# A change to a kernel

A Trainium2 kernel in Tile for eight cores. Each change is traced through the code before it is run; then its result is given, and at the end why.

## The inputs

From the reference program:

~~~python
D_MODEL = 1024
BATCH = 1
SEQ = 128
DEPTH = 2
DEC_BATCH = 1
DEC_SEQ = 1024
PAST_LEN = 128
GRID_W = 64
HEAD_DIM = 64
N_ATT_HEADS = 4
ATT_WIDTH = N_ATT_HEADS * 2 * HEAD_DIM
N_FOURIER_GROUPS = 4
FOURIER_GROUP_DIM = 64
FOURIER_WIDTH = N_FOURIER_GROUPS * FOURIER_GROUP_DIM
N_GMLP_HEADS = 4
GMLP_HEAD_DIM = 64
GMLP_WIDTH = N_GMLP_HEADS * GMLP_HEAD_DIM
CHUNK = 128
MIX_WIDTH = ATT_WIDTH + FOURIER_WIDTH + GMLP_WIDTH
IN_WIDTH = 4 * ATT_WIDTH + 2 * FOURIER_WIDTH + 3 * GMLP_WIDTH
ROPE_THETA = 10000.0
DEEPNORM_ALPHA = (2.0 * DEPTH) ** 0.25
DEEPNORM_BETA = (8.0 * DEPTH) ** -0.25
LN_EPS = 1e-5
RMS_EPS = 1e-5
BLOCK_Q = 128
kernel_name = 'hybrid_diffattn_fnet_gmlp_flow_step'
_drawn_inputs = setup_float32
def setup_float32(seed: int = 0) -> dict:
    key = jax.random.key(0)
    ks = jax.random.split(key, 20)
    f32 = jnp.float32
    def nrm(k, shape, s):
        return jax.random.normal(k, shape, f32) * s
    return {
        'x_prompt': nrm(ks[0], (BATCH, SEQ, D_MODEL), 1.0),
        'x_sample': nrm(ks[1], (DEC_BATCH, DEC_SEQ, D_MODEL), 1.0),
        'c': nrm(ks[2], (DEC_BATCH, D_MODEL), 1.0),
        'cache_k': nrm(ks[3], (DEC_BATCH, DEPTH, N_ATT_HEADS, PAST_LEN, 2 * HEAD_DIM), 1.0),
        'cache_v': nrm(ks[4], (DEC_BATCH, DEPTH, N_ATT_HEADS, PAST_LEN, 2 * HEAD_DIM), 1.0),
        'c_ctx': nrm(ks[5], (D_MODEL,), 1.0),
        'w_ada': nrm(ks[6], (DEPTH, D_MODEL, 3 * D_MODEL), D_MODEL ** -0.5),
        'b_ada': nrm(ks[7], (DEPTH, 3 * D_MODEL), 0.02),
        'w_in': nrm(ks[8], (DEPTH, D_MODEL, IN_WIDTH), D_MODEL ** -0.5),
        'w_out': nrm(ks[9], (DEPTH, MIX_WIDTH, D_MODEL), DEEPNORM_BETA * MIX_WIDTH ** -0.5),
        'lam_q1': nrm(ks[10], (DEPTH, HEAD_DIM), 0.1),
        'lam_k1': nrm(ks[11], (DEPTH, HEAD_DIM), 0.1),
        'lam_q2': nrm(ks[12], (DEPTH, HEAD_DIM), 0.1),
        'lam_k2': nrm(ks[13], (DEPTH, HEAD_DIM), 0.1),
        'subln_w': 1.0 + nrm(ks[14], (DEPTH, 2 * HEAD_DIM), 0.02),
        'fourier_w': nrm(ks[15], (DEPTH, N_FOURIER_GROUPS, FOURIER_GROUP_DIM, FOURIER_GROUP_DIM), FOURIER_GROUP_DIM ** -0.5),
        'gmlp_ws': nrm(ks[16], (DEPTH, N_GMLP_HEADS, CHUNK, CHUNK), CHUNK ** -0.5),
        'gmlp_bs': nrm(ks[17], (DEPTH, N_GMLP_HEADS, CHUNK), 0.02),
        'ln_g': 1.0 + nrm(ks[18], (DEPTH, D_MODEL), 0.02),
        'ln_b': nrm(ks[19], (DEPTH, D_MODEL), 0.02),
    }
def setup_float32(seed=0):
    import zlib
    import numpy as np
    out = dict(_drawn_inputs(seed))
    spreads = {}
    factors = {'cache_k': 6.319,
     'cache_v': 5.984,
     'lam_q1': 8.0,
     'lam_k1': 8.0,
     'lam_q2': 5.034,
     'lam_k2': 4.164,
     'subln_w': 8.0,
     'gmlp_bs': 8.0}
    for name, (base, spread) in spreads.items():
        noise = np.random.default_rng([zlib.crc32(name.encode()), seed]).standard_normal(out[name].shape)
        drawn = base * np.exp(spread * noise) if base else spread * noise
        out[name] = __import__('jax').numpy.asarray(drawn.astype(out[name].dtype))
    for name, factor in factors.items():
        out[name] = (out[name] * factor).astype(out[name].dtype)
    return out
def setup_inputs():
    return {k: jnp.asarray(v).astype(jnp.bfloat16) for k, v in setup_float32(0).items()}
~~~

## The kernel

This version passes the check below. Parts that the changes do not touch are left out, as marked.

~~~python
import math
import numpy as np
import ml_dtypes
import concourse.bass as bass
from concourse import mybir
BF = mybir.dt.bfloat16
F32 = mybir.dt.float32
I32 = mybir.dt.int32
ALU = mybir.AluOpType
ACTF = mybir.ActivationFunctionType
AX = mybir.AxisListType
G8 = [list(range(8))]
# ... lines 13 to 23 left out
def _consts():
# ... lines 25 to 37 left out
    for r in range(8):
# ... lines 39 to 41 left out
        a = pos * inv[d % 16][:, None]
        sign = np.where((d % 32) < 16, -1.0, 1.0)[:, None]
        per[r, :, 0:128] = np.cos(a)
        per[r, :, 128:256] = np.sin(a) * sign
        nc_ = r * 16 + np.arange(16)
        ac = 2 * np.pi * ((p[:, None] * nc_[None, :]) % 128) / 128
        per[r, :, 256:272] = np.cos(ac) / math.sqrt(128)
        per[r, :, 272:288] = -np.sin(ac) / math.sqrt(128)
        for j in range(8):
            l = j * 128 + p
            al = 2 * np.pi * ((l[:, None] * n[None, :]) % 1024) / 1024
# ... lines 53 to 79 stand in the diff
        for k in self.owner.pop(id(tile))[0]:
            self.bank[k] = self.cur
    def start(self, ready, after, since):
        ts = [self.ev.get(a) if not isinstance(a, float) else a for a in after]
        return None if None in ts else max([ready if since is None else since] + ts)
    def find(self, kind, t0):
        if kind == "S":
            c = [(max(self.bank[k] for k in ks), ks) for ks in self.GROUPS.values() if all(self.bank[k] is not None for k in ks)]
            return min(c, default=None)
        c = [(max(self.bank[k], t0), (k,)) for k in ("z0", "z1") if self.bank[k] is not None]
        want = [self.start(r[2], r[3][1], r[3][2]) for r in self.streams if r[3][0] == "S"]
        if all(w is None or w > t0 + 2.5 for w in want):
            c += [(max(t, t0), (k,)) for k, t in self.bank.items() if k[0] == "S" and t is not None]
        return min(c, default=None)
# ... lines 94 to 100 stand in the diff
                ks = None
                if kind:
                    f = self.find(kind, t0)
                    if f is None:
                        continue
                    t0, ks = max(t0, f[0]), f[1]
                for e, d in alts.items():
                    b = max(t0, self.t[e])
# ... lines 109 to 119 stand in the diff
            r = e
            if ks:
                r = self.make(ks[0][:2] if len(ks) == 3 else ks[0])
                for k in ks:
                    self.bank[k] = None
                self.owner[id(r)] = (ks, r)
            try:
                st[3] = st[0].send(r)
            except StopIteration:
                self.streams.remove(st)
def kernel(tc, ins, outs):
    nc = tc.nc
    V, S, T, P, Y = nc.vector, nc.scalar, nc.tensor, nc.gpsimd, nc.sync
# ... lines 133 to 135 left out
    with tc.sbuf_pool(name="w", bufs=1) as W, tc.sbuf_pool(name="a", bufs=1) as A, \
# ... lines 137 to 140 left out
        def bank(tag):
# ... lines 142 to 153 left out
        def zt(shape=None, dt=F32):
            turn[0] ^= 1
            return shaped(bank("z%d" % turn[0]), shape or [128, 512], dt)
        def st():
            turn[1] ^= 1
            return bank("S%d" % turn[1])
        Q = Streams(bank)
        ET = mybir.EngineType
        with tc.manual_schedule(engines={ET.PE, ET.Activation, ET.DVE, ET.SP}):
# ... lines 163 to 166 left out
            def ld(out, in_, after=None):
# ... lines 168 to 170 left out
                if after is not None:
                    dep(i, after, "load order")
                chain.append(i)
# ... lines 174 to 189 left out
            def load_win(l, name, c0, n, after=None):
# ... lines 191 to 199 left out
                for k in range(0, 8, 8 * 256 // n):
                    ld(t[:, k:k + 2048 // n, :], src[:, k:k + 2048 // n, :], after)
                win[l][name] = t
            def load_wout(l):
                t = W.tile([128, 8, 1024], BF, name=f"wout{l}", tag="wout")
# ... lines 205 to 232 left out
            def rstd_rows(src, name):
                p = src.shape[0]
                bs = B.tile([p, 2, 6], F32, tag=name + "_b", name=name + "b")
                for i in range(2):
                    V.bn_stats(bs[:, i, :], src[:, 512 * i:512 * i + 512])
                mv = B.tile([p, 2], F32, tag=name + "_m", name=name + "m")
                V.bn_aggr(mv[:], bs[:].rearrange("p a b -> p (a b)"))
# ... lines 240 to 242 left out
            def norm_rows(src, st=None):
                m, rs = st or rstd_rows(src, "ln" + str(src.shape[0]))
                n = B.tile([src.shape[0], 1024], BF, tag="nrm" + str(src.shape[0]), name="nrm")
# ... lines 246 to 251 left out
            def norm_cols(src, out):
# ... lines 253 to 259 left out
                for i, t in enumerate((hi, sq)):
# ... lines 261 to 274 left out
                out.append(t)
# ... lines 276 to 307 left out
            xc = B.tile([128, 8, 16], F32, tag="xc", name="xc", bufs=2)
            S.copy(xc[:], xcp[:])
# ... lines 310 to 316 left out
            load_win(0, "v", 1024, 512, after=m0i)
# ... lines 318 to 323 left out
            for i, n in enumerate(["lam_q1", "lam_k1", "lam_q2", "lam_k2"]):
# ... lines 325 to 345 left out
            def load_lnp(l):
                g_ = W.tile([128, 1024], BF, name=f"gR{l}", tag="gR")
                b_ = W.tile([128, 1024], BF, name=f"bR{l}", tag="bR")
                ld(out=g_[:], in_=ins["ln_g"][l:l + 1, :].to_broadcast([128, 1024]))
                ld(out=b_[:], in_=ins["ln_b"][l:l + 1, :].to_broadcast([128, 1024]))
                return g_, b_
            RL = (("f", 2048), ("m", 2816), ("gf", 2304), ("u", 2560), ("gm", 3072))
# ... lines 353 to 372 left out
                    V.tensor_scalar_add(nlam[:, l:l + 1], nlp[:, l:l + 1], -lam_init[l])
                    V.tensor_scalar_mul(idL[:, l, :], ident, nlam[:, l:l + 1])
                    V.tensor_scalar_mul(subs[:, l:l + 1], v2T[:, 32 + l:33 + l], (1.0 - lam_init[l]) * math.sqrt(128.0))
            v2T = A.tile([128, 34], F32, name="v2T")
            nlam = W.tile([128, 2], F32, name="nlam")
            subs = W.tile([128, 2], F32, name="subs")
            lam_init = [0.8 - 0.6 * math.exp(-0.3 * l) for l in range(2)]
            ckT = W.tile([128, 2, 4, 128], BF, name="ckT")
            wsT = W.tile([128, 2, 4, 128], BF, name="wsT")
            wsTo = W.tile([128, 2, 4, 16], BF, name="wsTo")
            cw = W.tile([128, 2, 2, 2, 128], BF, name="cw")
# ... lines 384 to 390 stand in the diff
                    T.transpose(pp[:, h, :], src[:, h, :], ident)
                (copy or V.tensor_copy)(dst, pp[:])
            qcp = W.tile([128, 4, 32], BF, name="qcp")
            V.memset(qcp[:], 0.0)
            idL = W.tile([128, 2, 128], BF, name="idL")
            qp = W.tile([128, 2, 4, 128], BF, name="qp")
            V.memset(qp[:], 0.0)
            for l in range(2):
                w = win[l]
                lat = l == 1
                mg = modg[l][:].rearrange("p r (j m) -> p (r j) m", m=2)
# ... lines 402 to 428 left out
                s = st()
# ... lines 430 to 450 left out
                s = st()
# ... lines 452 to 459 left out
                s = st()
# ... lines 461 to 498 left out
                s = st()
                rowproj(s[:, 0:256], w["f"], 0, 256)
                rowproj(s[:, 512:768], w["m"], 0, 256)
                for t in range(4):
                    wt = w["f"] if t < 2 else w["m"]
                    ctxproj(s[:, 1024 + 16 * t:1040 + 16 * t], wt, (t % 2) * 128)
                S.copy(pf[:, 0:256], s[:, 0:256])
                V.tensor_copy(pf[:, 256:320], s[:, 1024:1088])
                S.copy(vm[:, 0:4, :].rearrange("p a b -> p (a b)"), s[:, 512:768])
                fall = W.tile([128, 8, 320], BF, name="fall", tag="fall")
                gather(fall[:], pf[:], "f")
                sg = B.tile([128, 8, R], BF, tag="sg", name="sg")
                uT = B.tile([128, 2, R], BF, tag="uT", name="uT")
                mT = B.tile([128, 8, R], BF, tag="mT", name="mT")
# ... lines 513 to 519 stand in the diff
                        z = shaped(z_, [128, 2, R])
                        for t in range(2):
                            proj(z[:, t, :], wt, c0 + t * 128)
                        if a is None:
                            e = yield op(A=.3, V=.36)
                            CP[e](uT[:], z)
                            Q.free(z_)
                            Q.done("u")
                            continue
                        yield op(V=.37)
                        zs = B.tile([128, 2, R], F32, tag={"a": "zsa", "b": "zsb", "c": "ksb", "d": "pk"}[tag], name="zs")
                        V.tensor_scalar_max(zs[:], z, -80.0)
                        Q.free(z_)
                        yield op(A=.34)
                        e = B.tile([128, 2, R], F32, tag={"a": "tha", "b": "thb", "c": "qsb", "d": "pv"}[tag], name="th")
                        S.activation(e[:], zs[:], ACTF.Exp, scale=-1.0)
                        yield op(A=.34)
                        S.activation(e[:], e[:], ACTF.Ln, bias=1.0)
                        yield op(A=.34)
                        S.activation(e[:], e[:], ACTF.Exp, scale=-1.0)
                        g = yield op(V=.38, G=.75)
                        EG[g].tensor_tensor(sg[:, a:a + 2, :], zs[:], e[:], ALU.mult)
                        Q.done(("sg", a))
                probs = {}
                def scores(h, m):
                    s = yield op("S", P=.52, after=["kall"])
                    T.matmul(s[:, 1024:1152], qp[:, m, h, :], ckT[:, l, h, :], start=True, stop=True)
                    for j in range(2):
                        T.matmul(s[:, 512 * j:512 * j + 512], qp[:, m, h, :], kall[:, 4 * j:4 * j + 4, 128 * h:128 * h + 128], start=True, stop=True)
                    yield op(V=1.27)
                    ng = B.tile([128, 1], F32, tag="ls_g", name="ng", bufs=8)
                    V.tensor_reduce(ng[:], s[:, 0:1152], axis=AX.X, op=ALU.max, negate=True)
                    yield op(A=1.2, after=[("aT", 0, j0) for j0 in (0, 5) if h == 3])
                    pe = B.tile([128, 1152], BF, tag="ls_p%d%d" % (h % 3, m), name="pe")
                    sm = B.tile([128, 1], F32, tag="ls_m", name="sm", bufs=8)
                    S.activation(pe[:], s[:, 0:1152], ACTF.Exp, bias=ng[:, 0:1], accum_out=sm[:])
                    probs[h, m] = (pe, sm)
                    Q.free(s)
                    Q.done(("p", h, m))
                def flip(h, aT, j0, n):
                    tp = yield op("z", P=.055 * n)
                    tb = tp.bitcast(BF)
                    for j in range(n):
                        T.transpose(tb[:, 128 * j:128 * j + 128], probs[h, 1][0][:, (j0 + j) * 128:(j0 + j + 1) * 128], ident)
                    e = yield op(A=.055 + .106 * n, V=.065 + .067 * n)
                    CP[e](aT[:, j0:j0 + n, :], tb[:, 0:128 * n].rearrange("p (a b) -> p a b", a=n))
                    Q.free(tp)
                    Q.done(("aT", h, j0))
# ... lines 568 to 587 left out
                def values(h):
                    yield op(V=.0, after=[("p", h, 0), ("p", h, 1)] + [("av", h - 2)] * (h > 1))
                    s0 = probs[h, 0][1]
                    s1_ = probs[h, 1][1]
                    yield op(V=.08)
                    V.reciprocal(s1_[:], s1_[:])
                    yield op(V=.07)
                    V.tensor_scalar(s1_[:], s1_[:], s0[:, 0:1], nlam[:, l:l + 1], ALU.mult, ALU.mult)
                    pa, pb = probs[h, 0][0], probs[h, 1][0]
                    yield op(V=.4)
                    V.tensor_scalar_mul(pb[:], pb[:], s1_[:, 0:1])
                    e = yield op(V=.67, G=3.05)
# ... lines 600 to 606 stand in the diff
                        rhs = vall[:, j, 128 * h:128 * h + 128] if j < 8 else cv[:, l, h, :]
                        T.matmul(o, aT[:, j, :], rhs, start=(j == 0), stop=(j == 8))
                    Q.done(("av", h))
                    rs = yield from rms(o, s0, "lr", 4)
                    yield op(V=.2)
                    osb = B.tile([128, 128], BF, tag="osb", name="osb", bufs=4)
                    V.tensor_scalar_mul(osb[:], o, rs[:, 0:1])
                    Q.free(tp)
                    tp = yield op("z", P=.06, after=[("sg", h // 2 * 2)])
                    ob = tp.bitcast(BF)[:, 0:128]
                    T.transpose(ob, osb[:], ident)
                    yield op(V=.2)
                    V.scalar_tensor_tensor(mT[:, h, 0:128], ob, subs[:, l:l + 1], sg[:, h, 0:128], ALU.mult, ALU.mult)
                    Q.free(tp)
                    Q.done(("mT", h))
# ... lines 622 to 625 left out
                def tr4(src, dst):
                    z_ = yield op("z", P=.3)
                    z = shaped(z_, [128, 4, 128], BF)
                    for t in range(4):
                        T.transpose(z[:, t, :], src[:, t].rearrange("p r i -> p (r i)") if len(src.shape) == 4 else src[:, t], ident)
                    e = yield op(A=.48, V=.35)
                    CP[e](dst, z)
                    Q.free(z_)
                def norm_cols(src, out):
                    t0 = Q.cur
                    yield op(A=.16)
                    hi = B.tile([128, 8, 16], BF, tag="chi", name="chi")
                    S.copy(hi[:], src)
# ... lines 639 to 645 stand in the diff
                            T.matmul(ps[:, i, :], onesk[:], t[:, k, :], start=(k == 0), stop=(k == 7))
                    yield op(V=.1)
                    m = B.tile([128, 2, 16], F32, tag="cm", name="cm")
                    V.tensor_copy(m[:], ps)
                    Q.free(z_)
                    yield op(V=.08)
                    v_ = B.tile([128, 16], F32, tag="cv_", name="cv_")
                    V.tensor_mul(v_[:], m[:, 0, :], m[:, 0, :])
                    yield op(V=.08)
                    V.tensor_sub(v_[:], m[:, 1, :], v_[:])
                    t0 = Q.cur
# ... lines 657 to 661 left out
                    yield op(since=t0, V=.2)
# ... lines 663 to 666 left out
                    out.append(t)
                xcn = []
                def context(xc, last):
                    yield op(V=.35, G=.55, after=["kall"])
                    V.tensor_copy(kcf[:], kall[:, :, 512:576].rearrange("p r (t i) -> p t r i", t=4))
                    yield op(G=.55, after=["vall"])
                    P.tensor_copy(zcf[:], vall[:, :, 512:576].rearrange("p r (t i) -> p t r i", t=4))
                    Q.done("zcf")
                    xa = B.tile([128, 8, 16], F32, tag="xa", name="xa")
                    P.tensor_scalar(xa[:], xc[:], ALPHA, 0.0, ALU.mult, ALU.add)
                    pr = []
                    for m in range(2):
# ... lines 679 to 692 left out
                        pr.append((pe, sm))
                    (p0, s0), (p1, s1_) = pr
                    d = yield from weights(s0, s1_, "cw", 1)
                    b3 = yield op("z", P=.12, after=["vc"])
# ... lines 697 to 704 left out
                                 start=True, stop=True, tile_position=(0, 32 * h))
                    rs = yield from rms(b3[:, 128:256], s0, "cr", 1)
                    yield op(V=.2)
                    oc = B.tile([128, 128], BF, tag="oc", name="oc")
                    V.tensor_scalar_mul(oc[:], b3[:, 128:256], rs[:, 0:1])
                    Q.free(b3)
                    b3 = yield op("z", P=.06, after=[("sg", 0), ("sg", 2)])
                    ob = b3.bitcast(BF)[:, 0:128]
                    T.transpose(ob, oc[:], ident)
                    yield op(V=.2)
# ... lines 715 to 721 stand in the diff
                            T.matmul(yp[:, t, :], w["out"][:, k, 128 * t:128 * t + 128], mT[:, k, 128:R], start=(k == 0), stop=(k == 7))
                    yield op(V=.2)
                    rc = B.tile([128, 8, 16], F32, tag="rc", name="rc")
                    V.tensor_mul(rc[:], yp, bl(mg[:, 16:24, 1], 16))
                    Q.free(yp_)
                    yield op(V=.2)
                    V.tensor_add(rc[:], rc[:], xa[:])
                    got = []
                    yield from norm_cols(rc[:], got)
                    yield op(V=.2)
                    xn = B.tile([128, 8, 16], F32, tag="xc", name="xc", bufs=2)
# ... lines 733 to 735 left out
                    xcn.append(xn)
# ... lines 737 to 753 left out
                def context_kv():
                    yield op(V=.0, after=["zcf"])
                    yield from tr4(zcf, vc[:].rearrange("p (a b) -> p a b", a=4))
                    Q.done("vc")
                    yield from tr4(kcf, kc[:])
                    Y.dma_start(out=outs[3][0, l].rearrange("h k d -> k h d"), in_=vc[:].rearrange("p (h d) -> p h d", h=4))
                    Y.dma_start(out=outs[2][0, l].rearrange("h k d -> k h d"), in_=kc[:])
                fc = B.tile([128, 256], BF, tag="fc", name="fc")
                def split_rows():
                    yield op(G=.55, after=["fall"])
                    zf_ = B.tile([128, 4, 8, 16], BF, tag="zfc", name="zfc")
                    P.tensor_copy(zf_[:], fall[:, :, 256:320].rearrange("p r (t i) -> p t r i", t=4))
                    z_ = yield op("z", P=.3)
                    zp = shaped(z_, [128, 512], BF)
                    for t in range(4):
                        T.transpose(zp[:, 128 * t:128 * t + 128], zf_[:, t].rearrange("p r i -> p (r i)"), ident)
                    yield op(A=.27)
                    S.copy(vm[:, 4:8, :].rearrange("p a b -> p (a b)"), zp[:, 256:512])
                    Q.done("vm")
                    yield op(A=.27)
                    S.copy(fc[:], zp[:, 0:256])
                    Q.free(z_)
                    Q.done("fc")
                def fourier():
                    s = yield op("z", P=1.75, after=["fall", "per"])
                    for b in range(2):
                        for j in range(8):
                            T.matmul(s[:, 256 * b:256 * b + 256], fall[:, j, 128 * b:128 * b + 128],
                                     per[:, 288 + 256 * j:544 + 256 * j], start=(j == 0), stop=(j == 7))
                    yield op(A=.48)
                    zf = B.tile([128, 2, 2, R], BF, tag="zf", name="zf")
                    S.copy(zf[:, :, :, 0:128], s[:, 0:512].rearrange("p (a b c) -> p a b c", a=2, b=2))
                    Q.free(s)
                    s2 = yield op("z", P=.1, after=["fc", "cw", ("sg", 4)])
                    for b in range(2):
                        T.matmul(s2[:, 32 * b:32 * b + 32], fc[:, 128 * b:128 * b + 128], per[:, 256:288], start=True, stop=True)
                    yield op(V=.13)
                    V.tensor_copy(zf[:, :, :, 128:R], s2[:, 0:64].rearrange("p (a b c) -> p a b c", a=2, b=2))
                    yield op(P=.3)
                    fp = s2[:, 64:64 + 2 * R].rearrange("p (a b) -> p a b", a=2)
                    for b in range(2):
                        for j in range(2):
                            T.matmul(fp[:, b, :], cw[:, l, b, j, :], zf[:, b, j, :], start=(j == 0), stop=(j == 1))
                    yield op(V=.37)
                    V.tensor_mul(mT[:, 4:6, :], fp, sg[:, 4:6, :])
                    Q.free(s2)
                    Q.done("mixf")
                def gmlp():
                    yield op(A=.5, after=["vm"])
# ... lines 803 to 806 left out
                    yield op(since=Q.ev["vm"], V=.6)
# ... lines 808 to 812 left out
                    t0 = Q.cur
                    yield op(V=.07)
                    vt = B.tile([128, 8], F32, tag="vt", name="vt")
                    V.tensor_mul(vt[:], vs[:], vs[:])
                    yield op(V=.07)
                    V.scalar_tensor_tensor(vt[:], vq[:], 1.0 / 64, vt[:], ALU.mult, ALU.subtract)
                    yield op(A=.19)
                    S.activation(vt[:], vt[:], ACTF.Ln, bias=epsT[:, 0:1])
                    yield op(A=.1)
                    S.activation(vt[:], vt[:], ACTF.Exp, scale=-0.5)
                    vn = B.tile([128, 8, 64], BF, tag="vn", name="vn")
                    vd = B.tile([128, 8, 64], F32, tag="rq2", name="vd")
                    e = yield op(since=t0, V=.6, G=1.0)
# ... lines 826 to 832 stand in the diff
                        T.matmul(o[:, 0:128], vn[:, h, :], wsT[:, l, h, :], start=True, stop=True)
                        T.matmul(o[:, 128:R], vn[:, 4 + h, :], wsTo[:, l, h, :], start=True, stop=True)
                    yield op(V=.37)
                    gt_ = B.tile([128, 2, R], BF, tag="gt_", name="gt_")
                    V.tensor_add(gt_[:], sp, bsT[:, l])
                    Q.free(z_)
                    e = yield op(V=.2, G=.75, after=["u"])
                    EG[e].tensor_tensor(gt_[:], gt_[:], uT[:], ALU.mult)
                    e = yield op(V=.2, G=.75, after=[("sg", 6)])
                    EG[e].tensor_tensor(mT[:, 6:8, :], gt_[:], sg[:, 6:8, :], ALU.mult)
                    Q.done("mixg")
                def gate_row():
                    gd = B.tile([128, 8, 128], BF, tag="rq1", name="gd")
                    yield op(G=2.8)
                    for k in range(8):
                        P.tensor_scalar(gd[:, k, :], ident, mg[:, 16 + k, 0:1], 1.0, ALU.mult, ALU.mult)
                    for i in range(2):
                        gp = yield op("z", P=.22)
                        T.matmul(gp[:], ones1[:], gd[:, 4 * i:4 * i + 4, :], start=True, stop=True)
                        e = yield op(A=.48, V=.6)
                        CP[e](gB[:, 512 * i:512 * i + 512], gp[:])
                        Q.free(gp)
                    Q.done("gB")
                def params_b():
                    yield op(V=.0, after=["small"])
                    yield from tr4(gw[:, l], wsT[:, l])
                    yield op(A=.12)
                    S.copy(wsTo[:, l], wsT[:, l, :, bass.ds(pidp * 16, 16)])
                    Q.done("ws")
                    yield op(A=.27)
# ... lines 863 to 868 stand in the diff
                        for j in range(2):
                            T.matmul(pp[:, pr, j, :], com[:, 256 + j * 128:384 + j * 128], wf[:, l, pr, :], start=True, stop=True)
                    e = yield op(A=.48, V=.6)
                    CP[e](cw[:, l], pp)
                    Q.free(z_)
                    Q.done("cw")
                def tail():
                    s = yield op("S", P=1.75, after=["mixf", "mixg", "wout"] + [("p", h, m) for h in range(4) for m in range(2)])
                    for i in range(2):
                        for k in (4, 5, 6, 7):
                            T.matmul(s[:, 512 * i:512 * i + 512], mT[:, k, 0:128], w["out"][:, k, 512 * i:512 * i + 512], start=(k == 4), stop=False)
                    for h in range(3):
                        yield op(P=.45, after=[("mT", h)])
# ... lines 882 to 884 left out
                    bs = B.tile([128, 2, 6], F32, tag="lnr_b", name="lnrb")
                    ts = []
                    for i in range(2):
                        yield op(P=.22, after=[("mT", 3)])
                        T.matmul(s[:, 512 * i:512 * i + 512], mT[:, 3, 0:128], w["out"][:, 3, 512 * i:512 * i + 512], start=False, stop=True)
                        ts.append(Q.cur)
                    if l == 1:
                        Q.done("end")
                    for i in range(2):
                        sl = slice(512 * i, 512 * i + 512)
                        yield op(since=ts[i], V=.6, after=["gB"])
# ... lines 896 to 899 left out
                        V.bn_stats(bs[:, i, :], rr[:, sl])
# ... lines 901 to 903 left out
                    V.bn_aggr(mv[:], bs[:].rearrange("p a b -> p (a b)"))
                    t0 = Q.cur
# ... lines 906 to 910 left out
                    for i in range(2):
                        sl = slice(512 * i, 512 * i + 512)
                        yield op(since=t0, V=.6)
# ... lines 914 to 919 left out
                    xrn.append(xn)
                    if l == 0:
                        bs = B.tile([128, 2, 6], F32, tag="ln128_b", name="ln128b")
                        for i in range(2):
                            yield op(V=.6)
                            V.bn_stats(bs[:, i, :], xn[:, 512 * i:512 * i + 512])
                        yield op(V=.1)
                        mv = B.tile([128, 2], F32, tag="ln128_m", name="ln128m")
                        V.bn_aggr(mv[:], bs[:].rearrange("p a b -> p (a b)"))
# ... lines 929 to 932 left out
                        S.activation(rs[:], rs[:], ACTF.Exp, scale=-0.5)
                        yield op(V=.4)
                        n = B.tile([128, 1024], BF, tag="nrm128", name="nrm")
                        V.tensor_scalar(n[:], xn[:], mv[:, 0:1], rs[:, 0:1], ALU.subtract, ALU.mult)
                        xrn.append(n)
                        Q.done("end")
                def keep_warm():
                    while "end" not in Q.ev:
                        z = yield op("z", P=.22)
                        if "end" not in Q.ev:
# ... lines 943 to 949 stand in the diff
                            T.matmul(mp[:, t, :], wada[1][:, k, t * 128:(t + 1) * 128], sc[:, :, k], start=(k == 0), stop=(k == 7))
                    yield op(V=.1)
                    m1 = A.tile([128, 3, 2], F32, name="mm1")
                    V.tensor_add(m1[:], mp, cT[:, 19:22].unsqueeze(2).to_broadcast([128, 3, 2]))
                    Q.free(z_)
                    gather(modg[1][:], m1[:].rearrange("p a b -> p (a b)"), "m")
                def prep_keys():
                    yield op(V=.0, after=["ck1"])
                    yield from tr4(ck[:, 1], ckT[:, 1])
                xrn = []
                for name, t in TIMES[l].items():
# ... lines 961 to 985 stand in the diff
                    nc0, nrm = xcn[1], xrn[1]
                    gR, bR = load_lnp(1)
                    load_wout(1)
            xs_all = W.tile([128, 8, 1024], BF, name="xs_all", tag="wkv")
            gather(xs_all[:], xr[:], "x")
            Y.dma_start(out=outs[1][0].rearrange("(r p) f -> p r f", p=128), in_=xs_all[:])
~~~

## The check

Each version is built for the chip and then run in the instruction-level simulator with its race detector on. The run must end, and the outputs must be finite and agree with the reference within bounds. A version can fail by a data race, a semaphore race, a deadlock, NaN or inf, wrong values, a read of memory that it has not written, or a refusal by the build. The simulator fills memory that was never written with NaN and refuses most reads of bytes that still belong to an earlier tile. Tile gives a tile its slot at its first write; tiles of one tag take their slots in the order in which the code first writes them, while other ready work may be reordered; a deadlock over slots is found when the kernel is built. The race detector takes semaphore waits and drains, with what follows from them, as order. Queue order serves between TensorE's matmuls and transposes, except in the row-tile case below; on another engine it does not order a compute instruction's write after an earlier compute instruction's read, whatever the distance. It also counts as data races, when nothing orders them, two engines on one PSUM bank and 32-partition quadrant, reads included; two matmuls from different row tiles of one tiling mode into one bank and quadrant; and two Pool instructions in which different Q7 cores both read or both write the same 16 partitions, the cores being counted from each operand's start partition. A wait on an engine's compute instruction covers its earlier compute instructions. Most reads of SBUF or PSUM bytes last written under another tensor's name are refused, padding included.

## Change 1, to the kernel above

~~~diff
--- before.py
+++ after.py
@@ -53,27 +53,47 @@
             per[r, :, 288 + j * 256:288 + j * 256 + 128] = np.cos(al) / 32
             per[r, :, 288 + j * 256 + 128:288 + (j + 1) * 256] = -np.sin(al) / 32
     return common.astype(bf), per.astype(bf)
-def op(bank=None, after=(), since=None, **alts):
-    if "P" in alts:
-        alts["P"] *= 1.22
-    return bank, after, since, alts
+def op(bank=None, after=(), since=None, cols=None, **alts):
+    if "P" in alts and cols is None:
+        cols = alts["P"] * 2400.0
+    return bank, after, since, alts, cols
 class Streams:
     LAT = 0.17
+    TICK = 3.4133
     GROUPS = {"S0": ("S00", "S01", "S02"), "S1": ("S10", "S11", "S12")}
     def __init__(self, make):
         self.make = make
         self.reset()
-    def reset(self):
+    def reset(self, phase=0.0, prio={}):
         self.t = dict.fromkeys("PAVG", 0.0)
         self.ev = {}
         self.streams = []
         self.cur = 0.0
-        self.owner = {}; self.busy={}
+        self.owner = {}
+        self.prio = prio
+        self.phase = phase
+        self.cols = {-1: 3100.0, -2: 3100.0}
         self.bank = dict.fromkeys(("z0", "z1") + self.GROUPS["S0"] + self.GROUPS["S1"], 0.0)
-    def spawn(self, gen, prio=0.0, at=None):
+    def speed(self, t):
+        k = int((t + self.phase) // self.TICK)
+        if self.cols.get(k - 1, 0.0) < 3100.0:
+            return 0.5
+        return 0.8125 if self.cols.get(k - 2, 0.0) >= 3100.0 else 1.0
+    def count(self, b, d, n):
+        k = int((b + self.phase) // self.TICK)
+        while n > 0:
+            f = min(1.0, ((k + 1) * self.TICK - self.phase - b) / d) if d > 0 else 1.0
+            self.cols[k] = self.cols.get(k, 0.0) + n * f
+            n -= n * f
+            d -= (k + 1) * self.TICK - self.phase - b
+            b = (k + 1) * self.TICK - self.phase
+            k += 1
+            if d <= 1e-9:
+                break
+    def spawn(self, gen, name):
         r = next(gen, None)
         if r is not None:
-            self.streams.append([gen, prio, self.cur if at is None else at, r])
+            self.streams.append([gen, self.prio.get(name, 0.0), self.cur, r, name])
     def done(self, name):
         self.ev[name] = self.cur
     def free(self, tile):
@@ -94,7 +114,7 @@
     def run(self):
         while self.streams:
             best = None
-            for i, (g, prio, ready, (kind, after, since, alts)) in enumerate(self.streams):
+            for i, (g, prio, ready, (kind, after, since, alts, cols), name) in enumerate(self.streams):
                 t0 = self.start(ready, after, since)
                 if t0 is None:
                     continue
@@ -109,11 +129,14 @@
                     key = (b + prio + (d if len(alts) > 1 else 0.0), prio, i)
                     if best is None or key < best[0]:
                         best = (key, i, e, b, d, ks)
-            assert best is not None, [(x[0], x[3]) for x in self.streams]
+            assert best is not None, [(x[4], x[3]) for x in self.streams]
             _, i, e, b, d, ks = best
             st = self.streams[i]
-            since = st[3][2]
-            self.t[e] = b + d; self.busy[e] = self.busy.get(e,0)+d
+            since, cols = st[3][2], st[3][4]
+            if e == "P":
+                d /= self.speed(b)
+                self.count(b, d, cols)
+            self.t[e] = b + d; print("PLAN %.2f %.2f %s %s %s" % (b, d, e, st[0].gi_code.co_name + ":" + str(st[0].gi_frame.f_lineno) + ":" + str(st[0].gi_frame.f_locals.get("h","")) + str(st[0].gi_frame.f_locals.get("m","") if st[0].gi_code.co_name=="scores" else ""), ks))
             end = b + d + self.LAT
             self.cur = end
             st[2] = end if since is None else max(st[2], end)
@@ -384,7 +407,8 @@
             pidp = S.partition_id()
             TIMES = [dict(kall=0., vall=1.5, fall=8., per=9.2, small=12.5, wout=21., wada1=24., ck1=31., wgf=0., wu=0., wgm=3., wg=5.7),
                      dict(kall=2., vall=5., fall=8., per=0., small=0., wout=5., wgf=0., wu=0., wgm=0., wg=0.)]
-            WARM = (44, 0)
+            PRIO = [dict(context=-0.89, context_kv=-0.89, flip0=-1.36, flip1=-0.86, flip2=-0.89, flip3=-1.13, fourier=-0.93, gate0=-0.89, gate2=-0.78, gate4=-0.89, gate6=-0.89, gateNone=-0.89, gate_row=-0.89, gmlp=-0.92, keep_warm=0.05, params_b=-1.27, prep_keys=-0.02, prep_next=0.0, scores0=-0.89, scores1=-0.89, scores2=-0.89, scores3=-0.89, split_rows=-0.89, tail=-0.89, values0=-0.89, values1=-0.89, values2=-0.89, values3=-0.89),
+                    dict(context=-0.37, context_kv=-0.3, flip0=-1.03, flip1=-0.51, flip2=-0.63, flip3=-0.38, fourier=-0.19, gate0=-0.37, gate2=-1.77, gate4=-0.37, gate6=-0.37, gateNone=-0.37, gate_row=0.0, gmlp=-0.49, keep_warm=0.6, params_b=-0.82, scores0=-1.34, scores1=-0.37, scores2=-0.37, scores3=-0.37, split_rows=-0.37, tail=-0.03, values0=-0.37, values1=-0.37, values2=-0.29, values3=-0.37)]
             def trans4(src, dst, copy=None):
                 pp = zt([128, 4, 128], BF)
                 for h in range(4):
@@ -513,7 +537,7 @@
                 gB = B.tile([128, 1024], BF, tag="gB", name="gB")
                 CP = {"A": S.copy, "V": V.tensor_copy, "G": P.tensor_copy}
                 EG = {"V": V, "G": P}
-                Q.reset()
+                Q.reset(0.0, PRIO[l])
                 def gates(*jobs):
                     for name, wt, c0, a, tag in jobs:
                         z_ = yield op("z", P=1.0, after=[name])
@@ -600,7 +624,7 @@
                     EG[e].tensor_tensor(pb[:], pa[:], pb[:], ALU.add)
                     aT = B.tile([128, 9, 128], BF, tag="aT%d" % (h % 2), name="aT")
                     for j0, n in ((0, 5), (5, 4)):
-                        Q.spawn(flip(h, aT, j0, n))
+                        Q.spawn(flip(h, aT, j0, n), "flip%d" % h)
                     tp = yield op("z", P=.55, after=[("aT", h, j0) for j0 in (0, 5)] + ["vall"])
                     o = tp[:, 0:128]
                     for j in range(9):
@@ -639,7 +663,7 @@
                     yield op(since=t0, V=.2)
                     sq = B.tile([128, 8, 16], BF, tag="csq", name="csq")
                     V.tensor_mul(sq[:], src, src)
-                    z_ = yield op("z", P=.3)
+                    z_ = yield op("z", P=.2, cols=256.0)
                     ps = shaped(z_, [128, 2, 16])
                     for i, t in enumerate((hi, sq)):
                         for k in range(8):
@@ -715,7 +739,7 @@
                     V.scalar_tensor_tensor(mT[:, 0:4, 128:R], ob.rearrange("p (h i) -> p h i", h=4)[:, :, 0:16],
                                            subs[:, l:l + 1], sg[:, 0:4, 128:R], ALU.mult, ALU.mult)
                     Q.free(b3)
-                    yp_ = yield op("z", P=1.3, after=["mixf", "mixg", "wout"])
+                    yp_ = yield op("z", P=.75, cols=1024.0, after=["mixf", "mixg", "wout"])
                     yp = shaped(yp_, [128, 8, 16])
                     for t in range(8):
                         for k in range(8):
@@ -826,7 +850,7 @@
                     EG[e].tensor_tensor(vd[:], vm[:], bl(vs[:], 64), ALU.subtract)
                     e = yield op(V=.6, G=1.0)
                     EG[e].tensor_tensor(vn[:], vd[:], bl(vt[:], 64), ALU.mult)
-                    z_ = yield op("z", P=.5, after=["ws"])
+                    z_ = yield op("z", P=.5, after=["ws", "bs"])
                     sp = shaped(z_, [128, 2, R])
                     for h in range(4):
                         o = sp[64 * (h % 2):64 * (h % 2) + 64, h // 2, :]
@@ -863,6 +887,7 @@
                     S.copy(bsT[:, l, :, 0:128], bsf[:, l])
                     yield op(A=.1)
                     S.copy(bsT[:, l, :, 128:R], bsf[:, l, :, bass.ds(pidp * 16, 16)])
+                    Q.done("bs")
                     z_ = yield op("z", P=.3)
                     pp = shaped(z_, [128, 2, 2, 128])
                     for pr in range(2):
@@ -943,7 +968,7 @@
                             T.matmul(z, onesk[:], wz[:], start=True, stop=True)
                         Q.free(z)
                 def prep_next():
-                    z_ = yield op("z", P=1.0, after=["wada1"])
+                    z_ = yield op("z", P=.3, cols=50.0, after=["wada1"])
                     mp = shaped(z_, [128, 3, 2])
                     for t in range(3):
                         for k in range(8):
@@ -961,25 +986,15 @@
                     Q.ev[name] = t
                 for h in range(4):
                     for m in range(2):
-                        Q.spawn(scores(h, m), .05 * h)
+                        Q.spawn(scores(h, m), "scores%d" % h)
                 for h in range(4):
-                    Q.spawn(values(h), .04 * h)
-                for i, job in enumerate((("wgf", w["gf"], 0, 4, "a"), ("wu", w["u"], 0, None, "a"), ("wg", w["g"], 0, 0, "c"),
-                                         ("wgm", w["gm"], 0, 6, "b"), ("wg", w["g"], 256, 2, "d"))):
-                    Q.spawn(gates(job), .1)
-                Q.spawn(context(xc, l == 1), .1)
-                Q.spawn(context_kv(), .1)
-                Q.spawn(split_rows(), .1)
-                Q.spawn(fourier(), .1)
-                Q.spawn(gmlp(), .1)
-                Q.spawn(gate_row(), .2)
-                Q.spawn(params_b(), .3)
-                if l == 0:
-                    Q.spawn(prep_next(), .3)
-                    Q.spawn(prep_keys(), .4)
-                Q.spawn(tail())
-                Q.spawn(keep_warm(), .25)
-                Q.run(); print("EVS", l, sorted([(round(v,1),k) for k,v in Q.ev.items()], key=lambda x:x[0]), Q.t, Q.busy)
+                    Q.spawn(values(h), "values%d" % h)
+                for job in (("wgf", w["gf"], 0, 4, "a"), ("wu", w["u"], 0, None, "a"), ("wg", w["g"], 0, 0, "c"),
+                            ("wgm", w["gm"], 0, 6, "b"), ("wg", w["g"], 256, 2, "d")):
+                    Q.spawn(gates(job), "gate%s" % job[3])
+                for g_ in (context(xc, l == 1), context_kv(), split_rows(), fourier(), gmlp(), gate_row(), params_b(), tail(), keep_warm()) + ((prep_next(), prep_keys()) if l == 0 else ()):
+                    Q.spawn(g_, g_.__name__)
+                Q.run()
                 xc = xcn[0]
                 xr = xrn[0]
                 if l == 0:
~~~

### Trace

1. Hunks in order.
- `op` returns five fields, adding `cols`, and drops the 1.22 factor.
- `Streams.reset` takes `phase, prio`, adds a `cols` table and drops `busy`.
- `speed` and `count` are new planning helpers.
- `spawn(gen, name)` stores `[gen, prio, cur, r, name]`.
- `run` unpacks the longer tuples, stretches PE durations and prints `PLAN`.
- `WARM` gives way to `PRIO`.
- `Q.reset(0.0, PRIO[l])`, and `flip` is spawned under a name.
- Costs change in `norm_cols`, the `yp_` matmuls and `prep_next`.
- `gmlp` waits for `"bs"` too, and `params_b` gains `Q.done("bs")`.
- The spawns are rewritten, and the order of `keep_warm` and `prep_next` swaps.

No shape, AP, tag or instruction changes. What changes is the order in which the streams issue code, and so the program order of the manually scheduled engines.

2. Does the Python hold together? `r[3]` of a stream is still the op tuple, so `find` reading `r[3][0]`, `r[3][1]`, `r[3][2]` gets kind, after and since. `run` unpacks five stream fields and five op fields. `st[3][2], st[3][4]` are since and cols. `e == "P"` implies `"P" in alts`, so `cols` was filled by `alts["P"] * 2400.0` or given. The print has five format fields and five values. `st[0].gi_frame` exists because the stream is suspended when it is printed, and it comes before the `send`. `g_.__name__` of a generator is its function's name, and `self.prio.get(name, 0.0)` tolerates absent keys.

3. Does `count` terminate? First trip: b=0, d=.52, n=1248, k=0, so f=min(1, 3.4133/.52)=1, n becomes 0 and the loop ends. Crossing trip: b=3.2, d=.5 gives f=.4266, n falls to 57%, d becomes .2867, b=3.4133, k=1, then f=1 and it ends. `speed` returns .5, .8125 or 1.0, never zero, and the seeds `-1` and `-2` cover k=0.

4. Can the planner hit its assert? A stream that holds a bank and then waits on an event is the concern. `scores(3, m)` holds an S group while waiting for `("aT", 0, 0)` and `("aT", 0, 5)`. Those need `("p",0,0)` and `("p",0,1)`, then z banks. Within a layer the priorities of `scores0` are equal to or below those of `scores3` (-0.89 each; -1.34 against -0.37), and ties go to the lower index, so head 0 takes S first. Flips take z0 or z1, whose printed holders proceed with plain ops. `tail` holds S while waiting for `("mT", h)` and `"gB"`, both made through z banks, and it starts only after every `("p", h, m)`. No circular hold appears in the printed lines.

5. `keep_warm` loops `while "end" not in Q.ev`. Each turn moves `self.t["P"]` on, so its key rises by about .2 per turn and other streams with finite keys win eventually. `tail` sets "end" in both layers: at l=1 after its last matmul, at l=0 in the final branch. The loop closes.

6. Can a reader now be issued before its writer, so that it reads unwritten bytes? Pairs by event:
- `bsT` is written by two `S.copy`, the second at `bsT[:, l, :, 128:R]`. The reader `V.tensor_add(gt_[:], sp, bsT[:, l])` formerly followed only "ws", which is set before those copies. With priorities moved that could have inverted. `z_ = yield op("z", P=.5, after=["ws", "bs"])` now places it behind both, and `Q.done("bs")` stands after the second copy.
- `wsTo` is copied before `Q.done("ws")`.
- `cw` is read after "cw", `fc` after "fc".
- `uT` is read after "u"; `sg` pairs after ("sg", 0/2/4/6). In `fourier` the ("sg", 4) wait is on the `s2` op, ahead of the multiply.
- `vm[:, 4:8]` is written before "vm", and `Q.ev["vm"]` is looked up after that wait.
- `zcf` and `kcf` are both copied before `Q.done("zcf")`, which `context_kv` awaits.
- `vc` is read after "vc".
- `gB` is read after "gB", set after both halves.
- `mT` rows 4-7 are read after "mixf" and "mixg", and rows 0-3 after ("mT", h); `context` writes columns 128:R of rows 0-3 itself before `yp`.

Each printed consumer has its event.

7. Layer crossings: `ckT[:, 1]` and `modg[1]` are written in `prep_keys` and `prep_next` of layer 0, and `Q.run()` returns only when all streams are empty. The l=1 readers come later whatever the priorities.

8. Slot order is where a reordered PE, ACT or DVE stream could deadlock: a new tile's first write ahead of the old tile's last reader.
- `ls_p%d%d`: head 3 reuses head 0's slots. Its Exp waits for both ("aT", 0, ...), set once the flips' transposes and copies are issued; pa's last reader, the `ALU.add`, is earlier still.
- `aT%d`: flips of head h are spawned after the wait on ("av", h-2), set after its nine matmuls.
- `ls_g` and `ls_m` have 8 bufs for 8 scores; `osb` has 4 for 4 heads.
- Gates use separate tag sets a, b, c, d, and `wu` writes only `uT`.

These hold in any order.

9. `rq1` (`gd`) and `rq2` (`vd`), and tags in `context`'s middle and `rms`, may be shared with unprinted tiles. Lines 679-692, 803-806 and 568-587 are left out, so nothing can be concluded there.

10. PSUM: a bank stays None in the planner from allocation to `Q.free`, called after its last reader is issued, so two streams never interleave groups in one bank. By the Trainium skill's PSUM page a `first_mm` clears bits over the whole bank and written quadrants; `tail` keeps one open group in each of its two banks, and `fourier`'s `fp` groups run one after another. Tile puts semaphores between engines. The next write to a bank behind `keep_warm`'s matmul is TensorE behind TensorE.

11. `WARM` is removed. No printed line uses it, and `keep_warm` runs off "end". `self.busy` was read only by the replaced print. The DMAs that printed lines start within the run are `context_kv`'s stores on SP, plus `prep_next`'s gather whose queue is not shown; no printed line makes one wait on the other.

12. Weighing: the change is a re-planning of issue order with one dependency added to match. The riskiest new access is the `bsT` read in `gmlp`, closed by `after=["ws", "bs"]`. The remaining risk is a slot deadlock through unprinted tag sharing under the new order. The forecast is that it passes.

Verdict before the run: it passes the check (chance of passing: 77 in 100).

### Result

The version passed the check.

## Why change 1 passed

A near version read memory that it had not written, or went out of bounds:

~~~text
concourse.bass_interp.WorkerFailure: Worker process crashed during simulation: 2 (exit code 1), 3 (exit code 1), 5 (exit code 1), 6 (exit code 1), 8 (exit code 1)
Worker 2 raised RuntimeError: Attempt to read data for sbuf tensor bsT_256 (id: 41) accessed memory that's partially uninitialized
(The other workers' errors are in this exception's `raised`, and on stderr.)
~~~

From that version to this one (the hunks that bear on the fault; 8 others are left out):

~~~diff
--- before.py
+++ after.py
@@ -385,5 +408,6 @@
             TIMES = [dict(kall=0., vall=1.5, fall=8., per=9.2, small=12.5, wout=21., wada1=24., ck1=31., wgf=0., wu=0., wgm=3., wg=5.7),
                      dict(kall=2., vall=5., fall=8., per=0., small=0., wout=5., wgf=0., wu=0., wgm=0., wg=0.)]
-            WARM = (44, 0)
+            PRIO = [dict(context=-0.89, context_kv=-0.89, flip0=-1.36, flip1=-0.86, flip2=-0.89, flip3=-1.13, fourier=-0.93, gate0=-0.89, gate2=-0.78, gate4=-0.89, gate6=-0.89, gateNone=-0.89, gate_row=-0.89, gmlp=-0.92, keep_warm=0.05, params_b=-1.27, prep_keys=-0.02, prep_next=0.0, scores0=-0.89, scores1=-0.89, scores2=-0.89, scores3=-0.89, split_rows=-0.89, tail=-0.89, values0=-0.89, values1=-0.89, values2=-0.89, values3=-0.89),
+                    dict(context=-0.37, context_kv=-0.3, flip0=-1.03, flip1=-0.51, flip2=-0.63, flip3=-0.38, fourier=-0.19, gate0=-0.37, gate2=-1.77, gate4=-0.37, gate6=-0.37, gateNone=-0.37, gate_row=0.0, gmlp=-0.49, keep_warm=0.6, params_b=-0.82, scores0=-1.34, scores1=-0.37, scores2=-0.37, scores3=-0.37, split_rows=-0.37, tail=-0.03, values0=-0.37, values1=-0.37, values2=-0.29, values3=-0.37)]
             def trans4(src, dst, copy=None):
                 pp = zt([128, 4, 128], BF)
@@ -827,5 +851,5 @@
                     e = yield op(V=.6, G=1.0)
                     EG[e].tensor_tensor(vn[:], vd[:], bl(vt[:], 64), ALU.mult)
-                    z_ = yield op("z", P=.5, after=["ws"])
+                    z_ = yield op("z", P=.5, after=["ws", "bs"])
                     sp = shaped(z_, [128, 2, R])
                     for h in range(4):
@@ -864,4 +888,5 @@
                     yield op(A=.1)
                     S.copy(bsT[:, l, :, 128:R], bsf[:, l, :, bass.ds(pidp * 16, 16)])
+                    Q.done("bs")
                     z_ = yield op("z", P=.3)
                     pp = shaped(z_, [128, 2, 2, 128])
@@ -962,23 +987,13 @@
                 for h in range(4):
                     for m in range(2):
-                        Q.spawn(scores(h, m), .05 * h - .6)
+                        Q.spawn(scores(h, m), "scores%d" % h)
                 for h in range(4):
-                    Q.spawn(values(h), .04 * h - .6)
-                for i, job in enumerate((("wgf", w["gf"], 0, 4, "a"), ("wu", w["u"], 0, None, "a"), ("wg", w["g"], 0, 0, "c"),
-                                         ("wgm", w["gm"], 0, 6, "b"), ("wg", w["g"], 256, 2, "d"))):
-                    Q.spawn(gates(job), .1)
-                Q.spawn(context(xc, l == 1), .1)
-                Q.spawn(context_kv(), .1)
-                Q.spawn(split_rows(), .1)
-                Q.spawn(fourier(), .1)
-                Q.spawn(gmlp(), .1)
-                Q.spawn(gate_row(), .2)
-                Q.spawn(params_b(), .3)
-                if l == 0:
-                    Q.spawn(prep_next(), .3)
-                    Q.spawn(prep_keys(), .4)
-                Q.spawn(tail())
-                Q.spawn(keep_warm(), .25)
-                Q.run(); print("EVS", l, sorted([(round(v,1),k) for k,v in Q.ev.items()], key=lambda x:x[0]), Q.t, Q.busy)
+                    Q.spawn(values(h), "values%d" % h)
+                for job in (("wgf", w["gf"], 0, 4, "a"), ("wu", w["u"], 0, None, "a"), ("wg", w["g"], 0, 0, "c"),
+                            ("wgm", w["gm"], 0, 6, "b"), ("wg", w["g"], 256, 2, "d")):
+                    Q.spawn(gates(job), "gate%s" % job[3])
+                for g_ in (context(xc, l == 1), context_kv(), split_rows(), fourier(), gmlp(), gate_row(), params_b(), tail(), keep_warm()) + ((prep_next(), prep_keys()) if l == 0 else ()):
+                    Q.spawn(g_, g_.__name__)
+                Q.run()
                 xc = xcn[0]
                 xr = xrn[0]
~~~

The place that could break most easily is the read `V.tensor_add(gt_[:], sp, bsT[:, l])` in `gmlp`. `Streams` fixes the order in which code is issued, and Tile derives dependencies from that traced order. A read traced ahead of its write gets no wait for it.

In `params_b` the event "ws" is set before both copies into `bsT`, so `after=["ws"]` leaves them uncovered. Two lines close this: `after=["ws", "bs"]`, and `Q.done("bs")`, which stands after the copy into `bsT[:, l, :, 128:R]`.

The near version has neither line. Its `scores` and `values` priorities carry `- .6`, while `params_b` stays at .3 behind `gmlp` at .1. Its run stopped on `bsT_256`, "partially uninitialized". The message does not name the reading instruction; the printed reader is that add, and "partially" likely means that one copy was still missing.

The kernel before the change also waits only for "ws". What protected it was the order its costs and priorities happened to give. In the passing version `params_b=-1.27` against `gmlp=-0.92` helps in layer 0, but only the event guarantees the order. The rule that a read of unwritten bytes is refused comes from the check and the message.

On a chip. No chip run of this version is shown, and a pass in the simulator leaves that open.

The trace in hindsight. The forecast was right, and step 6 decided it: the `bsT` read is ordered by "bs".

Step 1: "No shape, AP, tag or instruction changes" claims too much. The plan also picks the engine where an `op` offers several, as in `e = yield op(A=.3, V=.36)`, and it sets how many matmuls `keep_warm` issues, so both may change with the costs and priorities.

Step 3: "b=0, d=.52" is false. `d /= self.speed(b)` runs before `count`, and the seeds give .8125, so d is .64; f is still 1.

Step 4: "Flips take z0 or z1" is false. `find` also adds S banks when every S request has no start or one later than `t0 + 2.5`.

Step 5: "about .2 per turn" is too low: .22 divided by 1.0, .8125 or .5 gives .22, .27 or .44, and the stream is ready again only `LAT` = .17 later, so the key rises by at least .39, .44 or .61. That the loop closes still holds.

Steps 4, 8, 9 and 10 rested partly on left-out lines. The pass settles the slot-deadlock doubt of step 9 and the planner assert of step 4 for this build.

To carry over. When a change alters priorities or costs in a planner that decides trace order, check for each buffer that the event its reader awaits is set after the last write to the part of that buffer that it reads, not merely somewhere in the same writer.
